# A change to a kernel

A Trainium2 kernel in Tile. Each change is traced through the code before it is run; then its result is given, and at the end why.

## The inputs

From the reference program:

~~~python
D_MODEL = 1024
BATCH = 1
SEQ = 512
DEPTH = 2
RET_HEADS = 4
RET_DK = 128
RET_DV = 256
RET_QK = RET_HEADS * RET_DK
RET_V = RET_HEADS * RET_DV
RET_CHUNK = 128
ROPE_BASE = 10000.0
SB_HEADS = 8
SB_DH = 64
SB_W = SB_HEADS * SB_DH
SB_BLOCK = 128
FF = ((8 * D_MODEL + 3 * 256 - 1) // (3 * 256)) * 256
NORM_EPS = 1e-6
IN_SPLITS = (RET_QK, RET_QK, RET_V, RET_V, SB_W, SB_W, SB_W, D_MODEL, D_MODEL)
IN_COLS = sum(IN_SPLITS)
kernel_name = "hybrid_retention_stickbreaking_gated"
_drawn_inputs = setup_inputs
def setup_inputs(seed: int = 0) -> dict:
    key = jax.random.key(seed)
    ks = jax.random.split(key, 10)
    f32 = jnp.float32
    def w(k, shape, fan_in):
        return jax.random.normal(k, shape, f32) * (fan_in ** -0.5)
    return {
        "x": jax.random.normal(ks[0], (BATCH, SEQ, D_MODEL), f32),
        "norm_mix": 1.0 + 0.02 * jax.random.normal(ks[1], (DEPTH, D_MODEL), f32),
        "w_in": w(ks[2], (DEPTH, D_MODEL, IN_COLS), D_MODEL),
        "w_ret_o": w(ks[3], (DEPTH, RET_V, D_MODEL), RET_V),
        "w_sb_o": w(ks[4], (DEPTH, SB_W, D_MODEL), SB_W),
        "w_out": w(ks[5], (DEPTH, D_MODEL, D_MODEL), D_MODEL),
        "norm_ffn": 1.0 + 0.02 * jax.random.normal(ks[6], (DEPTH, D_MODEL), f32),
        "w_gate_up": w(ks[7], (DEPTH, D_MODEL, 2 * FF), D_MODEL),
        "w_down": w(ks[8], (DEPTH, FF, D_MODEL), FF),
        "norm_final": 1.0 + 0.02 * jax.random.normal(ks[9], (D_MODEL,), f32),
    }
def setup_inputs(seed=0):
    import zlib
    import numpy as np
    out = dict(_drawn_inputs(seed))
    spreads = {}
    factors = {'norm_ffn': 2.759, 'norm_final': 2.853}
    for name, (base, spread) in spreads.items():
        noise = np.random.default_rng([zlib.crc32(name.encode()), seed]).standard_normal(out[name].shape)
        drawn = base * np.exp(spread * noise) if base else spread * noise
        out[name] = __import__('jax').numpy.asarray(drawn.astype(out[name].dtype))
    for name, factor in factors.items():
        out[name] = (out[name] * factor).astype(out[name].dtype)
    return out
~~~

## The kernel

This version passes the check below.

~~~python
from contextlib import ExitStack
import numpy as np
import concourse.bass as bass
import concourse.tile as tile
from concourse import mybir
from concourse._compat import with_exitstack
F32 = mybir.dt.float32
F32R = mybir.dt.float32r
I32 = mybir.dt.int32
BF16 = mybir.dt.bfloat16
AF = mybir.ActivationFunctionType
ALU = mybir.AluOpType
P = 128
D = 1024
T = 512
L = 2
KC = D // P
NT = T // P
RH, DK, DV = 4, 128, 256
SH, SD = 8, 64
FF = 2816
NF = FF // P
EPS = 1e-6
NEG = -1e30
ORDER = "S0 A0 B0 C0 S1 T0 U0+A1 V0+B1 C1 S2 T1 U1+A2 V1+B2 C2 S3 T2 U2+A3 V2+B3 C3 -0 T3 U3 V3"
WARM = 8
DOWN = [(0, 8), (8, 15), (15, 22)]
class Trunk:
    def __init__(self, ctx, tc):
        self.tc, self.nc = tc, tc.nc
        pool = lambda name, bufs, **k: ctx.enter_context(tc.tile_pool(name=name, bufs=bufs, **k))
        self.const = pool("const", 1)
        self.wp = pool("wp", 3)
        self.low = pool("low", 33)
        self.rawp = pool("rawp", 3)
        self.res = pool("res", 1)
        self.sm = pool("sm", 2)
        self.slots = pool("slots", 39)
        self.psg = pool("psg", 4, space=bass.MemoryType.PSUM)
        self.psa = pool("psa", 4, space=bass.MemoryType.PSUM)
    def unit(self, src, n=1024):
        nc = self.nc
        raw = self.rawp.tile([P, 1024], F32, name="raw", tag="raw")
        with self.tc.issue_after(self.last_load):
            nc.sync.dma_start(out=raw[:, :n], in_=src)
        hi = self.wp.tile([P, 1024], F32R, name="whi", tag="whi")
        self.last_hi = nc.scalar.activation(hi[:, :n], raw[:, :n], AF.Copy).ins
        lo = self.wp.tile([P, 1024], F32R, name="wlo", tag="wlo")
        nc.vector.tensor_tensor(out=lo[:, :n], in0=raw[:, :n], in1=hi[:, :n], op=ALU.subtract)
        return hi, lo
    def slot(self, name, dt=F32, low=False):
        return (self.low if low else self.slots).tile([P, T], dt, name=name, tag="low" if low else "slot")
    def bank(self):
        return self.psg.tile([P, T], F32, name="g", tag="g")
    def abank(self):
        return self.psa.tile([P, T], F32, name="a", tag="a")
    def mm3(self, out, ah, al, bh, bl, start, stop):
        mm = self.nc.tensor.matmul
        mm(out, lhsT=ah, rhs=bh, start=start, stop=False)
        mm(out, lhsT=ah, rhs=bl, start=False, stop=False)
        self.last_mm = mm(out, lhsT=al, rhs=bh, start=False, stop=stop).ins
    def feature_tile(self, src, xs, ps=None, first=True, last=True, off=0):
        n = len(xs)
        hi, lo = self.unit(src, n * P) if not isinstance(src, tuple) else src
        if ps is None:
            ps = self.bank()
        for c, (xh, xl) in enumerate(xs):
            s = slice(off + c * P, off + (c + 1) * P)
            self.mm3(ps, hi[:, s], lo[:, s], xh, xl, first and c == 0, last and c == n - 1)
        return ps
    def token_tiles(self, srcs, xs, beside):
        ps = [self.bank() for _ in range(NT)]
        for u, src in enumerate(srcs):
            hi, lo = self.unit(src)
            for t in range(NT):
                for c in range(2):
                    xh, xl = xs[2 * u + c]
                    ts, s = slice(t * P, (t + 1) * P), slice(c * T, (c + 1) * T)
                    first, last = u == 0 and c == 0, u == KC // 2 - 1 and c == 1
                    self.mm3_swapped(ps[t], xh[:, ts], xl[:, ts], hi[:, s], lo[:, s], first, last)
            if u < len(srcs) - 1:
                beside()
        return ps
    def mm3_swapped(self, out, ah, al, bh, bl, start, stop):
        mm = self.nc.tensor.matmul
        mm(out, lhsT=ah, rhs=bh, start=start, stop=False)
        mm(out, lhsT=al, rhs=bh, start=False, stop=False)
        mm(out, lhsT=ah, rhs=bl, start=False, stop=stop)
    def rsqrt(self, v, new, on_act=False):
        nc = self.nc
        a, y = new("rs_a"), new("rs_y")
        yi = y.bitcast(I32)
        nc.vector.tensor_single_scalar(out=yi, in_=v.bitcast(I32), scalar=1, op=ALU.logical_shift_right)
        nc.vector.tensor_scalar(out=yi, in0=yi, scalar1=-1, scalar2=0x5F3759DF, op0=ALU.mult, op1=ALU.add)
        for _ in range(3):
            if on_act:
                nc.scalar.activation(a, y, AF.Square)
            else:
                nc.vector.tensor_tensor(out=a, in0=y, in1=y, op=ALU.mult)
            nc.vector.scalar_tensor_tensor(out=a, in0=a, scalar=-0.5, in1=v, op0=ALU.mult, op1=ALU.mult)
            nc.vector.scalar_tensor_tensor(out=y, in0=a, scalar=1.5, in1=y, op0=ALU.add, op1=ALU.mult)
        return y
    def rms_rows(self, acc, width, on_act=True):
        ps = self.abank()
        for i, part in enumerate(self.split(acc, "acc")):
            self.nc.tensor.matmul(ps, lhsT=self.onesr, rhs=part, start=i == 0, stop=i == 1)
        v = self.slot("rs_v")
        self.nc.vector.tensor_scalar(out=v, in0=ps, scalar1=1.0 / width, scalar2=EPS, op0=ALU.mult, op1=ALU.add)
        return self.rsqrt(v, self.slot, on_act)
    def rms_tokens(self, accs, width, ts=range(NT)):
        n = len(ts)
        ps = self.bank()
        for j, t in enumerate(ts):
            for i, acc in enumerate(accs):
                self.nc.tensor.matmul(ps[:, j : j + 1], lhsT=acc[:, t * P : (t + 1) * P], rhs=self.ones[:, 0:1], start=i == 0, stop=i == len(accs) - 1)
        nc, new = self.nc, lambda name: self.sm.tile([P, NT], F32, name=name, tag=name)[:, :n]
        v, r, a, y = new("rs_v"), new("rs_r"), new("rs_a"), new("rs_y")
        nc.scalar.activation(r, ps[:, :n], AF.Sqrt, bias=self.eps, scale=1.0 / width)
        nc.vector.tensor_scalar(out=v, in0=ps[:, :n], scalar1=1.0 / width, scalar2=EPS, op0=ALU.mult, op1=ALU.add)
        nc.vector.reciprocal(y, r)
        nc.vector.tensor_tensor(out=a, in0=y, in1=y, op=ALU.mult)
        nc.vector.scalar_tensor_tensor(out=a, in0=a, scalar=-0.5, in1=v, op0=ALU.mult, op1=ALU.mult)
        nc.vector.scalar_tensor_tensor(out=y, in0=a, scalar=1.5, in1=y, op0=ALU.add, op1=ALU.mult)
        return y
    def start_norm(self, which):
        self.norm_col = which
        self.acc = None
        self.xs = []
    def feed(self, c, square=True, keep=lambda ins: ins):
        nc, x, g = self.nc, self.x[c], self.norms[:, self.norm_col * KC + c : self.norm_col * KC + c + 1]
        xh = self.slot("xh", F32R, True)
        self.last_feed = keep(nc.scalar.activation(xh, x, AF.Copy, scale=g)).ins
        xl = self.slot("xl", F32R, True)
        keep(nc.vector.scalar_tensor_tensor(out=xl, in0=x, scalar=g, in1=xh, op0=ALU.mult, op1=ALU.subtract))
        self.xs.append((xh, xl))
        if square:
            self.square(c)
    def load_start(self, xT, norms, wq):
        nc, keep = self.nc, self.tc.keep_in_program_order
        keep(nc.scalar.preload_act_table_set("natural_log_exp_and_others"))
        z, ps = self.sm.tile([P, T], BF16, name="zeros", tag="zeros", bufs=1), self.abank()
        nc.vector.memset(z, 0.0)
        for _ in range(WARM):
            nc.tensor.matmul(ps, lhsT=z[:, :P], rhs=z, start=True, stop=True)
        def load(t, src):
            self.last_load = keep(nc.sync.dma_start(out=t, in_=src)).ins
        def part(c, lo, hi):
            raw, (h, l), s = raws[c], self.first[c], slice(lo, hi)
            load(raw[:, s], wq[c][:, s])
            keep(nc.scalar.activation(h[:, s], raw[:, s], AF.Copy))
            keep(nc.vector.tensor_tensor(out=l[:, s], in0=raw[:, s], in1=h[:, s], op=ALU.subtract))
        self.first = [(self.slot("whi", F32R), self.slot("wlo", F32R)) for _ in range(KC)]
        raws = [self.slot("raw") for _ in range(KC)]
        self.start_norm(0)
        nc.scalar.dma_start(out=self.norms, in_=norms)
        part(0, 0, P)
        for c in range(KC):
            load(self.x[c], xT[c * P : (c + 1) * P, :])
            self.feed(c, square=False, keep=keep)
            if c == 0:
                part(0, P, T)
            if c < KC - 1:
                part(c + 1, 0, T)
        with self.tc.issue_after(self.last_feed):
            for c in range(KC):
                self.square(c)
    def first_tiles(self):
        ps = [self.bank() for _ in range(4)]
        for c, ((xh, xl), (hi, lo)) in enumerate(zip(self.xs, self.first)):
            for i in range(4):
                s = slice(i * P, (i + 1) * P)
                self.mm3(ps[i], hi[:, s], lo[:, s], xh, xl, c == 0, c == KC - 1)
        return ps
    def square(self, c):
        nc, x = self.nc, self.x[c]
        if self.acc is None:
            self.acc = self.sm.tile([P, T], F32, name="acc", tag="acc", bufs=1)
            nc.scalar.activation(self.acc, x, AF.Square)
        else:
            sq = self.sm.tile([P, T], F32, name="sq", tag="sq", bufs=2) if self.norm_col else self.slot("sq")
            self.last_square = nc.scalar.activation(sq, x, AF.Square).ins
            nc.gpsimd.tensor_tensor(out=self.acc, in0=self.acc, in1=sq, op=ALU.add)
    def split(self, src, name, low=False):
        nc = self.nc
        h, l = self.slot(name + "_h", F32R, low), self.slot(name + "_l", F32R, low)
        nc.scalar.activation(h, src, AF.Copy)
        nc.vector.tensor_tensor(out=l, in0=src, in1=h, op=ALU.subtract)
        return h, l
    def mixer(self, wf, wt, wsb, wro, wout, tabs, dec):
        nc, xs, slot = self.nc, self.xs, self.slot
        keys = []
        if self.first:
            first, banks = [], self.first_tiles()
            units = [self.unit(wf[12 + i]) for i in range(2)]
            with self.tc.issue_after(self.last_hi), self.tc.issue_after(self.last_square):
                for ps in banks:
                    first.append(slot("sq"))
                    copy = nc.scalar.activation(first[-1], ps, AF.Copy).ins
            keys = [self.feature_tile(units[0], xs)]
            with self.tc.issue_after(copy), self.tc.issue_after(self.last_mm):
                rb = self.rms_rows(self.acc, D, on_act=False)
            keys.append(self.feature_tile(units[1], xs))
        else:
            first = [self.feature_tile(wf[8], xs)]
            rb = self.rms_rows(self.acc, D)
        def scaled(u, name, ps=None):
            ps = ps or self.feature_tile(wf[u], xs)
            t = slot(name)
            self.last_scaled = nc.vector.tensor_tensor(out=t, in0=ps, in1=rb, op=ALU.mult).ins
            return t
        s_q, s_k = [], []
        def queries():
            for i in range(4):
                ps = first[i] if i < len(first) else self.feature_tile(wf[8 + i], xs)
                t = ps if self.first else slot("sq")
                nc.vector.scalar_tensor_tensor(out=t, in0=ps, scalar=SD**-0.5, in1=rb, op0=ALU.mult, op1=ALU.mult)
                s_q.append(t)
        if not self.first:
            queries()
        for i in range(4):
            s_k.append(scaled(12 + i, "sk", keys[i] if i < len(keys) else None))
        if self.first:
            with self.tc.issue_after(self.last_scaled):
                queries()
        self.first = None
        s_v = []
        cosr, sinr = slot("cosr"), slot("sinr")
        for i, t in enumerate((cosr, sinr)):
            nc.scalar.dma_start(out=t, in_=tabs[i])
            nc.vector.tensor_tensor(out=t, in0=t, in1=rb, op=ALU.mult)
        qk = {}
        def rope(which, pr):
            u = which * 4 + pr * 2
            a = self.feature_tile(wf[u], xs)
            beside()
            b = self.feature_tile(wf[u + 1], xs)
            t = [slot("rt") for _ in range(4)]
            for ti, (s, tab) in zip(t, ((a, cosr), (b, sinr), (a, sinr), (b, cosr))):
                nc.vector.tensor_tensor(out=ti, in0=s, in1=tab, op=ALU.mult)
            for j in range(2):
                dst, s = slot("qk"), slice(64 * j, 64 * j + 64)
                nc.vector.tensor_tensor(out=dst[0:64, :], in0=t[0][s, :], in1=t[1][s, :], op=ALU.subtract)
                nc.vector.tensor_tensor(out=dst[64:128, :], in0=t[2][s, :], in1=t[3][s, :], op=ALU.add)
                qk[which, 2 * pr + j] = dst
            beside()
        vc = {}
        def values(half):
            ps = self.token_tiles([wt[half * 4 + i] for i in range(4)], xs, beside)
            for t in range(NT):
                v, (h, l) = slot("v"), (slot("vc_h", F32R, True), slot("vc_l", F32R, True))
                vc[t, half] = h, l
                for j in range(2):
                    c = slice(j * DV, (j + 1) * DV)
                    s = self.sm.tile([P, 1], F32, name="vs", tag="vs")
                    nc.scalar.activation(v[:, c], ps[t][:, c], AF.Copy, scale=ytok[:, t : t + 1], accum_out=s)
                    m = self.sm.tile([P, 1], F32, name="vm", tag="vm")
                    nc.vector.tensor_single_scalar(out=m, in_=s, scalar=-1.0 / DV, op=ALU.mult)
                    nc.scalar.activation(h[:, c], v[:, c], AF.Identity, bias=m)
                    nc.vector.scalar_tensor_tensor(out=l[:, c], in0=v[:, c], scalar=m, in1=h[:, c], op0=ALU.add, op1=ALU.subtract)
        sbx = []
        if self.norm_col:
            self.tc.keep_in_program_order(nc.scalar.preload_act_table_set("natural_log_exp_and_others"))
        ops = {}
        def stacked(pr):
            q, k = s_q[pr], s_k[pr]
            ops[pr] = []
            for j in range(2):
                m, o = slice(64 * j, 64 * j + 64), slice(64 - 64 * j, 128 - 64 * j)
                qq, kk, kl = slot("qq", F32R), slot("kk", F32R), slot("kl", F32R)
                nc.scalar.activation(kk[m, :], k[m, :], AF.Copy)
                nc.scalar.activation(qq[m, :], q[m, :], AF.Copy)
                nc.vector.tensor_tensor(out=qq[o, :], in0=q[m, :], in1=qq[m, :], op=ALU.subtract)
                nc.scalar.activation(kk[o, :], k[m, :], AF.Copy)
                for r in (m, o):
                    nc.vector.tensor_tensor(out=kl[r, :], in0=k[m, :], in1=kk[m, :], op=ALU.subtract)
                ops[pr].append((qq, kk, kl))
        at, cx = {}, {}
        def stick_weights(pr, kind):
            for j in range(2):
                parts = {"A": [(3, 0)], "B": [(2, 0)], "C": [(1, 0), (0, 256)]}[kind]
                n = T if kind == "A" else T - P
                zb = self.abank()
                z = zb[:, :n]
                qq, kk, kl = ops[pr][j]
                for i, o in parts:
                    w, qs = (i + 1) * P, slice(i * P, (i + 1) * P)
                    u = max(w, 2 * P)
                    nc.tensor.matmul(zb[:, o : o + u], lhsT=qq[:, qs], rhs=kk[:, :u], start=True, stop=False, skip_group_check=True)
                    nc.tensor.matmul(zb[:, o : o + u], lhsT=qq[:, qs], rhs=kl[:, :u], start=False, stop=True, skip_group_check=True)
                    cx[pr, j, i] = (kind, j, o)
                w, s = slot("w")[:, :n], slot("z")[:, :n]
                nc.scalar.activation(w, z, AF.Abs)
                nc.scalar.activation(w, w, AF.Exp, scale=-1.0)
                nc.scalar.activation(w, w, AF.Ln, bias=1.0)
                nc.vector.scalar_tensor_tensor(out=w, in0=z, scalar=0.0, in1=w, op0=ALU.max, op1=ALU.add)
                for i, o in parts:
                    e = o + (i + 1) * P
                    keep = self.keep[:, T - (i + 1) * P :]
                    nc.vector.tensor_tensor_scan(out=s[:, o:e][:, ::-1], data0=keep[:, ::-1], data1=w[:, o:e][:, ::-1], initial=NEG, op0=ALU.mult, op1=ALU.subtract)
                nc.vector.tensor_tensor(out=s, in0=z, in1=s, op=ALU.add)
                self.last_exp = nc.scalar.activation(s, s, AF.Exp).ins
                at[pr, kind, j] = s
        place = {}
        def stick_turn(pr, second):
            groups = [("M", [(0, 2, 0), (1, 2, 256)]), ("L0", [(0, 1, 0), (0, 3, 384)]), ("L1", [(1, 1, 0), (1, 3, 384)]), ("K0", [(0, 0, 0)]), ("K1", [(1, 0, 0)])]
            for name, parts in groups[3:] if second else groups[:3]:
                ps, t = self.abank(), slot("at")
                for j, kb, o in parts:
                    for i in range(kb, NT):
                        kind, _, zo = cx[pr, j, i]
                        nc.tensor.transpose(out=ps[:, o + (i - kb) * P : o + (i - kb + 1) * P], in_=at[pr, kind, j][:, zo + kb * P : zo + (kb + 1) * P], identity=self.ident)
                    place[pr, j, kb] = t[:, o : o + (NT - kb) * P]
                if name[0] == "K":
                    nc.vector.tensor_copy(t, ps)
                else:
                    nc.scalar.activation(t, ps, AF.Copy)
        def stick_values(pr):
            o = self.abank()
            for kb in range(NT):
                for j in range(2):
                    h = 2 * pr + j
                    nc.tensor.matmul(o[64 * j : 64 * j + 64, kb * P :], lhsT=s_v[kb][:, h * SD : (h + 1) * SD], rhs=place[pr, j, kb], start=kb == 0, stop=kb == NT - 1)
            sbx.append(self.split(o, "sb"))
        ro, sqs = {}, []
        parts, ret = {}, {}
        def retention_split(h):
            parts[h] = [self.split(qk[i, h], "rqk") for i in range(2)]
        def retention_weights(h):
            q, k = qk[0, h], qk[1, h]
            (qh, ql), (kh, kl) = parts[h]
            at = ret[h] = []
            for j in range(NT):
                n, o = T - j * P, 0 if j < NT - 1 else P
                ps, ks = self.abank()[:, :n], slice(j * P, (j + 1) * P)
                if o:
                    nc.tensor.matmul(ps, lhsT=k[:, ks], rhs=q[:, j * P :], start=True, stop=True)
                else:
                    self.mm3(ps, kh[:, ks], kl[:, ks], qh[:, j * P :], ql[:, j * P :], True, True)
                a, ah, al = slot("sc"), slot("sc_h", F32R), slot("sc_l", F32R)
                nc.vector.tensor_tensor(out=a[:, o : o + n], in0=ps, in1=self.dec[h][:, :n], op=ALU.mult)
                if o:
                    nc.gpsimd.memset(a[:, :o], 0.0)
                ah, al, a = (t[:, : o + n] for t in (ah, al, a))
                nc.scalar.activation(ah, a, AF.Copy)
                nc.vector.tensor_tensor(out=al, in0=a, in1=ah, op=ALU.subtract)
                at.append((T - o - n, ah, al))
        def retention_values(h):
            sq2 = []
            for e in range(2):
                ps = self.abank()
                for j, (o, ah, al) in enumerate(ret[h]):
                    c = slice((h % 2) * DV + e * P, (h % 2) * DV + (e + 1) * P)
                    vh, vl = vc[j, h // 2]
                    self.mm3(ps[:, o:], vh[:, c], vl[:, c], ah, al, j == 0, j == NT - 1)
                o, s = slot("ro"), slot("rsq")
                nc.scalar.activation(o, ps, AF.Copy)
                nc.scalar.activation(s, ps, AF.Square)
                ro[2 * h + e] = o
                sq2.append(s)
            nc.gpsimd.tensor_tensor(out=sq2[0], in0=sq2[0], in1=sq2[1], op=ALU.add)
            sqs.append(sq2[0])
        def pieces():
            for steps in ORDER.split():
                for step in steps.split("+"):
                    kind, pr = step[0], int(step[1])
                    if kind == "S":
                        stacked(pr)
                    elif kind in "TU":
                        stick_turn(pr, kind == "U")
                    elif kind == "V":
                        stick_values(pr)
                    elif kind in "ABC":
                        stick_weights(pr, kind)
                yield
        ytok = self.sm.tile([P, NT], F32, name="ytok", tag="ytok")
        ps = self.abank()
        for t in range(NT):
            nc.tensor.transpose(out=ps[:, t * P : (t + 1) * P], in_=rb[:, t * P : (t + 1) * P], identity=self.ident)
        nc.vector.tensor_copy(ytok, ps[:, ::P])
        todo = pieces()
        beside = lambda: next(todo, None)
        ps = self.token_tiles([wt[8 + i] for i in range(4)], xs, beside)
        for t in range(NT):
            v = slot("sv")
            nc.scalar.activation(v, ps[t], AF.Copy, scale=ytok[:, t : t + 1])
            s_v.append(v)
        beside()
        for which in range(2):
            for pr in range(2):
                rope(which, pr)
        for half in range(2):
            values(half)
            beside()
        retention_split(0)
        self.dec = [slot("dec") for _ in range(RH)]
        for h in range(RH):
            nc.scalar.dma_start(out=self.dec[h], in_=dec[h])
        rg, rbh, retx = [], [], []
        def gate(j):
            s = slot("sig")
            with self.tc.issue_after(self.last_exp):
                nc.scalar.activation(s, rg[j], AF.Sigmoid)
            nc.vector.tensor_tensor(out=ro[j], in0=ro[j], in1=rg[j], op=ALU.mult)
            nc.vector.tensor_tensor(out=s, in0=s, in1=rbh[j // 2], op=ALU.mult)
            nc.vector.tensor_tensor(out=ro[j], in0=ro[j], in1=s, op=ALU.mult)
            retx.append(self.split(ro[j], "rt", True))
        for h in range(RH):
            rg.append(scaled(16 + 2 * h, "rg"))
            beside()
            retention_weights(h)
            if h:
                rbh.append(self.rms_rows(sqs[h - 1], DV))
            rg.append(scaled(17 + 2 * h, "rg"))
            beside()
            retention_values(h)
            if h < RH - 1:
                retention_split(h + 1)
        sbo = []
        def attention_out(i, us):
            t = scaled(32 + i, "gs")
            with self.tc.issue_after(self.last_exp):
                nc.scalar.activation(t, t, AF.Sigmoid)
            ps = self.feature_tile(us, sbx, off=(i % 2) * T)
            nc.vector.tensor_tensor(out=t, in0=ps, in1=t, op=ALU.mult)
            sbo.append(t)
        for i in range(8):
            if i % 2 == 0:
                us = self.unit(wsb[i // 2])
            attention_out(i, us)
            if i == 1:
                rbh.append(self.rms_rows(sqs[3], DV))
            gate(i)
        gr, mx = [], []
        for i in range(8):
            gr.append(scaled(24 + i, "gr"))
            nc.scalar.activation(gr[i], gr[i], AF.Sigmoid)
        for i in range(8):
            g = gr[i]
            ps = self.feature_tile(wro[i], retx)
            nc.vector.tensor_tensor(out=g, in0=ps, in1=g, op=ALU.mult)
            nc.vector.tensor_tensor(out=g, in0=g, in1=sbo[i], op=ALU.add)
            mx.append(self.split(g, "mx", True))
        for i in range(8):
            ps = self.feature_tile(wout[i], mx)
            nc.vector.tensor_tensor(out=self.x[i], in0=self.x[i], in1=ps, op=ALU.add)
            if i == 0:
                self.start_norm(self.norm_col + 1)
            self.feed(i)
    def ffn(self, wgu, wdn, last):
        nc, xs, slot = self.nc, self.xs, self.slot
        ax = []
        for f in range(NF):
            g = self.feature_tile(wgu[2 * f], xs)
            if f == 0:
                rb = self.rms_rows(self.acc, D)
            gs = slot("g")
            nc.vector.tensor_tensor(out=gs, in0=g, in1=rb, op=ALU.mult)
            nc.scalar.activation(gs, gs, AF.Silu)
            u = self.feature_tile(wgu[2 * f + 1], xs)
            us = slot("u")
            nc.vector.tensor_tensor(out=us, in0=u, in1=rb, op=ALU.mult)
            nc.vector.tensor_tensor(out=us, in0=us, in1=gs, op=ALU.mult)
            ax.append(self.split(us, "a", f < 8))
        if last:
            self.tc.keep_in_program_order(nc.scalar.preload_act_table_set("sqrt_and_others"))
        for i in range(KC - 1 if last else KC):
            ps = self.bank()
            for a, b in DOWN:
                self.feature_tile(wdn[i][:, a * P : b * P], ax[a:b], ps, a == 0, b == NF)
            nc.vector.tensor_tensor(out=self.x[i], in0=self.x[i], in1=ps, op=ALU.add)
            if i == 0:
                self.start_norm(self.norm_col + 1)
            if last:
                self.square(i)
                self.final_turn(i)
            else:
                self.feed(i)
        return ax
    def final_turn(self, c, lo=0, hi=T):
        nc = self.nc
        if c == 0:
            self.xt = [[self.slot("xt") for _ in range(2)] for _ in range(NT)]
        if c % 4 == 0:
            self.turned = [self.abank() for _ in range(NT)]
        xg = self.slot("xg")
        nc.scalar.activation(xg[:, lo:hi], self.x[c][:, lo:hi], AF.Copy, scale=self.norms[:, 4 * KC + c : 4 * KC + c + 1])
        for t in range(lo // P, hi // P):
            ps = self.turned[t]
            nc.tensor.transpose(out=ps[:, c % 4 * P : (c % 4 + 1) * P], in_=xg[:, t * P : (t + 1) * P], identity=self.ident)
            if c == 3:
                nc.vector.tensor_copy(self.xt[t][0], ps)
    def finish(self, wdn, ax, out):
        nc, c = self.nc, KC - 1
        units = [self.unit(wdn[c][:, a * P : b * P], (b - a) * P) for a, b in DOWN]
        for lo in (0, T // 2):
            hi = lo + T // 2
            ps = self.bank()[:, : T // 2]
            for (a, b), u in zip(DOWN, units):
                self.feature_tile(u, [(h[:, lo:hi], l[:, lo:hi]) for h, l in ax[a:b]], ps, a == 0, b == NF)
            x = self.x[c][:, lo:hi]
            nc.vector.tensor_tensor(out=x, in0=x, in1=ps, op=ALU.add)
            sq = self.slot("sq7")
            nc.scalar.activation(sq[:, lo:hi], x, AF.Square)
            self.final_turn(c, lo, hi)
            ts = range(lo // P, hi // P)
            y = self.rms_tokens([self.acc, sq], D, ts)
            for j, t in enumerate(ts):
                xt, rows = self.xt[t], slice(t * P, (t + 1) * P)
                nc.vector.tensor_scalar(out=xt[0], in0=xt[0], scalar1=y[:, j : j + 1], scalar2=None, op0=ALU.mult)
                nc.scalar.activation(xt[1], self.turned[t], AF.Copy, scale=y[:, j : j + 1])
                nc.sync.dma_start(out=out[rows, 0:T], in_=xt[0])
                nc.scalar.dma_start(out=out[rows, T:D], in_=xt[1])
    def run(self, xT, norms, tabs, dec, sqr, wq, wf, wt, wsb, wro, wout, wgu, wdn, out):
        nc = self.nc
        c = lambda shape, name, dt=F32: self.const.tile(shape, dt, name=name)
        self.norms = c([P, 5 * KC], "norms")
        self.x = [self.res.tile([P, T], F32, name=f"x{i}") for i in range(KC)]
        self.ident, self.ones = (c([P, P], n) for n in ("ident", "ones"))
        self.load_start(xT, norms, wq)
        for i, t in enumerate((self.ident, self.ones)):
            with self.tc.issue_after(self.last_load):
                nc.sync.dma_start(out=t, in_=sqr[i])
        self.onesr = c([P, P], "onesr", F32R)
        nc.vector.tensor_copy(self.onesr, self.ones)
        self.eps = c([P, 1], "eps")
        nc.gpsimd.memset(self.eps, EPS)
        self.keep = c([P, T], "keep", BF16)
        nc.gpsimd.memset(self.keep, 1.0)
        nc.gpsimd.affine_select(out=self.keep, in_=self.keep, pattern=[[-1, T]], base=T - P - 1, channel_multiplier=1, compare_op=ALU.not_equal, fill=0.0)
        for l in range(L):
            self.mixer(wf[l], wt[l], wsb[l], wro[l], wout[l], tabs, dec)
            ax = self.ffn(wgu[l], wdn[l], l == L - 1)
        self.finish(wdn[L - 1], ax, out)
@with_exitstack
def trunk(ctx, tc, *args):
    Trunk(ctx, tc).run(*args)
def _constants():
    half = DK // 2
    inv = np.float32(1.0) / (10000.0 ** (np.arange(half) / half)).astype(np.float32)
    ang = (inv[:, None] * np.arange(T, dtype=np.float32)[None, :]).astype(np.float64)
    tabs = np.stack([np.tile(f(ang), (2, 1)) for f in (np.cos, np.sin)])
    log_g = np.log1p(-np.exp2(-5.0 - np.arange(RH)))
    diff = np.arange(T)[None, :] - np.arange(P)[:, None]
    dec = np.exp(log_g[:, None, None] * np.maximum(diff, 0)[None]) * (diff >= 0)[None] * DK**-0.5
    sqr = np.stack([np.eye(P), np.ones((P, P))])
    return {k: np.ascontiguousarray(v.astype(np.float32)) for k, v in dict(tabs=tabs, dec=dec, sqr=sqr).items()}
def _columns(w, cols):
    k = w.shape[1] // P
    t = w[:, :, cols].reshape(L, k, P, -1, P)
    return np.ascontiguousarray(t.transpose(0, 3, 2, 1, 4)).reshape(L, -1, P, k * P)
def _rows(w, lo, n):
    t = w[:, :, lo : lo + n].reshape(L, KC // 2, 2, P, n // T, T)
    return np.ascontiguousarray(t.transpose(0, 4, 1, 3, 2, 5)).reshape(L, -1, P, 2 * T)
def kernel(**inputs):
    import concourse.bacc as bacc
    from concourse.bass_utils import run_bass_kernel_spmd
    a = {k: np.asarray(v) for k, v in inputs.items()}
    w_in, wgu = a["w_in"], a["w_gate_up"]
    rope = []
    for base in (0, RH * DK):
        for pr in range(2):
            for half in range(2):
                for h in (2 * pr, 2 * pr + 1):
                    rope += list(range(base + h * DK + half * 64, base + h * DK + half * 64 + 64))
    r = lambda lo, n: list(range(lo, lo + n))
    feat = rope + r(3072, 512) + r(3584, 512) + r(2048, 1024) + r(4608, 1024) + r(5632, 1024)
    gu = [c for f in range(NF) for base in (0, FF) for c in r(base + f * P, P)]
    norms = np.stack([a["norm_mix"][0], a["norm_ffn"][0], a["norm_mix"][1], a["norm_ffn"][1], a["norm_final"]])
    arrays = {
        "xT": np.ascontiguousarray(a["x"][0].T),
        "norms": np.ascontiguousarray(norms.reshape(5, KC, P).transpose(2, 0, 1)).reshape(P, 5 * KC),
        **_constants(),
        "wq": np.ascontiguousarray(w_in[0][:, 3072 : 3072 + T]).reshape(KC, P, T),
        "wf": _columns(w_in, feat),
        "wt": np.concatenate([_rows(w_in, 1024, 1024), _rows(w_in, 4096, 512)], 1),
        "wsb": np.ascontiguousarray(_columns(a["w_sb_o"], r(0, D)).reshape(L, 4, 2, P, T).transpose(0, 1, 3, 2, 4)).reshape(L, 4, P, 2 * T),
        "wro": _columns(a["w_ret_o"], r(0, D)),
        "wout": _columns(a["w_out"], r(0, D)),
        "wgu": _columns(wgu, gu),
        "wdn": _columns(a["w_down"], r(0, D)),
    }
    nc = bacc.Bacc("TRN2", target_bir_lowering=False, num_devices=1)
    args = [nc.dram_tensor(f"in_{k}", v.shape, F32, kind="ExternalInput").ap() for k, v in arrays.items()]
    args.append(nc.dram_tensor("out", (T, D), F32, kind="ExternalOutput").ap())
    with tile.TileContext(nc) as tc:
        trunk(tc, *args)
    res = run_bass_kernel_spmd(nc, [{f"in_{k}": v for k, v in arrays.items()}], core_ids=[0])
    return res.results[0]["out"][None]
~~~

## The check

Each version is built for the chip and then run in the instruction-level simulator with its race detector on. The run must end, and the outputs must be finite and agree with the reference within bounds. A version can fail by a data race, a semaphore race, a deadlock, NaN or inf, wrong values, a read of memory that it has not written, or a refusal by the build. The simulator fills memory that was never written with NaN and refuses most reads of bytes that still belong to an earlier tile. Tile gives a tile its slot at its first write; tiles of one tag take their slots in the order in which the code first writes them, while other ready work may be reordered; a deadlock over slots is found when the kernel is built.

## Change 1, to the kernel above

~~~diff
--- before.py
+++ after.py
@@ -24,7 +24,12 @@
 NEG = -1e30
 ORDER = "S0 A0 B0 C0 S1 T0 U0+A1 V0+B1 C1 S2 T1 U1+A2 V1+B2 C2 S3 T2 U2+A3 V2+B3 C3 -0 T3 U3 V3"
 WARM = 8
-DOWN = [(0, 8), (8, 15), (15, 22)]
+PLAIN = 5
+HALF = NF // 2
+EARLY = 7
+XLOW = 8
+A_LOW = list(range(PLAIN, HALF)) + [18, 19, 20, 21]
+L_LOW = [0, 1, 2] + A_LOW
 class Trunk:
     def __init__(self, ctx, tc):
         self.tc, self.nc = tc, tc.nc
@@ -446,36 +451,220 @@
             if i == 0:
                 self.start_norm(self.norm_col + 1)
             self.feed(i)
+    def add(self, out, a, b, op=ALU.add):
+        return self.tc.keep_in_program_order(self.nc.vector.tensor_tensor(out=out, in0=a, in1=b, op=op))
+    def act(self, out, a, f=AF.Copy):
+        return self.tc.keep_in_program_order(self.nc.scalar.activation(out, a, f))
+    def sub(self, out, a, b):
+        return self.add(out, a, b, ALU.subtract)
+    def raw_unit(self, src):
+        raw = self.rawp.tile([P, 1024], F32, name="raw", tag="raw")
+        self.nc.sync.dma_start(out=raw, in_=src)
+        return raw
+    def pair_weights(self, gate, up):
+        a, b = self.raw_unit(gate), self.raw_unit(up)
+        p, q = slice(0, T), slice(T, 2 * T)
+        wide = lambda: (self.wp.tile([P, 1024], F32R, name="whi", tag="whi"), self.wp.tile([P, 1024], F32R, name="wlo", tag="wlo"))
+        one = lambda n: (self.slot(n + "h", F32R), self.slot(n + "l", F32R))
+        w = {}
+        ah, al = wide()
+        self.act(ah, a)
+        yield w
+        s1 = self.slot("s1")
+        self.add(s1, b[:, p], b[:, q])
+        self.sub(al, a, ah)
+        w["A11"], w["A12"] = ((ah[:, s], al[:, s]) for s in (p, q))
+        h, l = w["A22"] = one("a22")
+        self.act(h, b[:, q])
+        h1, l1 = w["S1"] = one("s1")
+        self.act(h1, s1)
+        self.sub(l, b[:, q], h)
+        self.sub(b[:, p], a[:, p], b[:, p])
+        self.sub(b[:, q], a[:, p], s1)
+        bh, bl = wide()
+        self.act(bh, b)
+        self.add(a[:, q], a[:, q], b[:, q])
+        self.sub(l1, s1, h1)
+        self.sub(bl, b, bh)
+        w["S3"], w["S2"] = ((bh[:, s], bl[:, s]) for s in (p, q))
+        yield
+        h, l = w["S4"] = one("s4")
+        self.act(h, a[:, q])
+        self.sub(l, a[:, q], h)
+        yield
+    def pair_input(self, c, rb):
+        nc, tt = self.nc, self.nc.vector.tensor_tensor
+        h = T // 2
+        p, q = slice(0, h), slice(h, T)
+        b1, b2, u, v = (self.slot(n) for n in ("xn", "xn", "xu", "xv"))
+        for t, k in ((b1, c), (b2, c + 4)):
+            nc.vector.scalar_tensor_tensor(out=t, in0=self.x[k], scalar=self.norms[:, self.norm_col * KC + k : self.norm_col * KC + k + 1], in1=rb, op0=ALU.mult, op1=ALU.mult)
+        tt(out=u[:, p], in0=b1[:, q], in1=b1[:, p], op=ALU.subtract)
+        tt(out=u[:, q], in0=b2[:, q], in1=b1[:, q], op=ALU.subtract)
+        tt(out=v[:, p], in0=u[:, p], in1=b2[:, q], op=ALU.subtract)
+        tt(out=v[:, q], in0=b2[:, p], in1=v[:, p], op=ALU.add)
+        low = lambda: self.xlow.pop() if self.xlow else False
+        if c % 2 == 0:
+            l = low()
+            self.b11 = self.slot("xb_h", F32R, l), self.slot("xb_l", F32R, l)
+        s = slice(c % 2 * h, c % 2 * h + h)
+        hi, lo = (t[:, s] for t in self.b11)
+        nc.scalar.activation(hi, b1[:, p], AF.Copy)
+        tt(out=lo, in0=b1[:, p], in1=hi, op=ALU.subtract)
+        self.xf["B11"].append((hi, lo))
+        for t, names in ((b2, ("B21", "B22")), (u, ("T1", "T3")), (v, ("T2", "T4"))):
+            hi, lo = self.split(t, "xf", low())
+            for name, s in zip(names, (p, q)):
+                self.xf[name].append((hi[:, s], lo[:, s]))
+    def block(self, out, w, x, start):
+        hi, lo = w
+        for c, (xh, xl) in enumerate(self.xf[x]):
+            s = slice(c * P, (c + 1) * P)
+            for k, (l, r) in enumerate(((hi, xh), (lo, xh), (hi, xl))):
+                mm = self.nc.tensor.matmul(out, lhsT=l[:, s], rhs=r, start=start and c == 0 and k == 0, stop=c == 3 and k == 2, skip_group_check=True)
+                if c == 0 and k == 0:
+                    self.tc.keep_in_program_order(mm)
+    def activated(self, u, g, keep=lambda ins: ins):
+        f = len(self.ax)
+        a, hi = self.slot("a", F32, f in A_LOW), self.slot("a_h", F32R, f >= PLAIN)
+        keep(self.nc.vector.tensor_tensor(out=a, in0=u, in1=g, op=ALU.mult))
+        keep(self.nc.scalar.activation(hi, a, AF.Copy))
+        self.ax.append((hi, a))
+    def low_part(self, f):
+        hi, a = self.ax[f]
+        lo = self.slot("a_l", F32R, f in L_LOW)
+        self.sub(lo, a, hi)
+        self.ax[f] = hi, lo
+    def turn(self, prep=None):
+        if self.old:
+            x, zy, t, w = self.old
+            u3 = self.slot("u3")
+            self.act(u3[:, : T // 2], x[:, : T // 2])
+        first = next(prep) if prep else None
+        if self.done:
+            self.activated(*self.done, keep=self.tc.keep_in_program_order)
+        if self.old:
+            self.add(x[:, T // 2 :], zy[:, T // 2 :], u3[:, : T // 2])
+        self.open, self.old, self.done = self.old or self.open, None, None
+        return first
+    def last_products(self):
+        x, zy, t, w = self.open
+        self.block(x[:, : T // 2], w["A22"], "T4", False)
+        yield
+        self.block(zy[:, T // 2 :], w["S4"], "B22", False)
+        self.add(t, zy, t)
+        self.act(t, t, AF.Silu)
+        self.done, self.open = (x, t), None
+        yield
+    def step(self, w, prep, other=lambda: None):
+        p, q = slice(0, T // 2), slice(T // 2, T)
+        nxt = self.turn(prep)
+        behind = self.last_products() if self.open else iter(())
+        x, zy, t = self.bank(), self.abank(), self.slot("pu")
+        self.block(x[:, p], w["A11"], "B11", True)
+        self.act(t[:, p], x[:, p])
+        self.block(zy[:, p], w["A12"], "B21", True)
+        if prep:
+            next(prep)
+        else:
+            other()
+        next(behind, None)
+        self.block(x[:, p], w["S2"], "T2", False)
+        self.act(t[:, q], x[:, p])
+        self.block(zy[:, q], w["S1"], "T1", True)
+        if prep:
+            next(prep)
+        next(behind, None)
+        self.block(x[:, p], w["S3"], "T3", False)
+        self.old = x, zy, t, w
+        return nxt
     def ffn(self, wgu, wdn, last):
         nc, xs, slot = self.nc, self.xs, self.slot
-        ax = []
-        for f in range(NF):
+        self.ax, self.xf, self.xlow = [], {n: [] for n in ("B11", "B21", "B22", "T1", "T2", "T3", "T4")}, XLOW * [True]
+        self.old = self.open = self.done = None
+        weights = lambda f: self.pair_weights(wgu[2 * f], wgu[2 * f + 1])
+        for f in range(PLAIN):
             g = self.feature_tile(wgu[2 * f], xs)
             if f == 0:
                 rb = self.rms_rows(self.acc, D)
+            if f == PLAIN - 1:
+                prep = weights(PLAIN)
+                w = next(prep)
             gs = slot("g")
             nc.vector.tensor_tensor(out=gs, in0=g, in1=rb, op=ALU.mult)
             nc.scalar.activation(gs, gs, AF.Silu)
             u = self.feature_tile(wgu[2 * f + 1], xs)
+            if f == PLAIN - 1:
+                next(prep), next(prep)
             us = slot("u")
             nc.vector.tensor_tensor(out=us, in0=u, in1=rb, op=ALU.mult)
-            nc.vector.tensor_tensor(out=us, in0=us, in1=gs, op=ALU.mult)
-            ax.append(self.split(us, "a", f < 8))
+            self.activated(us, gs)
+            if f < 4:
+                self.pair_input(f, rb)
+        for half in range(2):
+            def lows():
+                self.units = self.down_units(wdn, half, 0)
+                for k in range(EARLY):
+                    self.low_part(half * HALF + k)
+            end = (HALF, NF - 1)[half]
+            for f in range(PLAIN if half == 0 else HALF + 1, end):
+                w = self.step(w, weights(f + 1))
+            self.step(w, None, lows)
+            self.turn()
+            if half == 0:
+                w = self.down(wdn, 0, range(KC), lambda: weights(HALF + 1))
         if last:
             self.tc.keep_in_program_order(nc.scalar.preload_act_table_set("sqrt_and_others"))
-        for i in range(KC - 1 if last else KC):
+        self.down(wdn, 1, range(KC - 1 if last else KC), None, last)
+    def down_units(self, wdn, half, i):
+        f0 = half * HALF
+        return [(a, b, self.unit(wdn[i][:, a * P : b * P], (b - a) * P)) for a, b in ((f0, f0 + 6), (f0 + 6, f0 + HALF))]
+    def down(self, wdn, half, tiles, weights, last=False):
+        nc, f0 = self.nc, half * HALF
+        f1 = f0 + HALF
+        for i in tiles:
             ps = self.bank()
-            for a, b in DOWN:
-                self.feature_tile(wdn[i][:, a * P : b * P], ax[a:b], ps, a == 0, b == NF)
+            units = self.down_units(wdn, half, i) if i else self.units
+            if i == 0:
+                behind = self.last_products() if half else iter(())
+                mm, where = nc.tensor.matmul, {f: (u, slice((f - a) * P, (f - a + 1) * P)) for a, b, u in units for f in range(a, b)}
+                def high(f):
+                    u, s = where[f]
+                    for k in range(2):
+                        mm(ps, lhsT=u[k][:, s], rhs=self.ax[f][0], start=f == f0 and k == 0, stop=False)
+                def low(f):
+                    u, s = where[f]
+                    mm(ps, lhsT=u[0][:, s], rhs=self.ax[f][1], start=False, stop=f == f1 - 1)
+                for f in range(f0 + EARLY, f1 - 1):
+                    self.low_part(f)
+                for f in range(f0, f1 - 1):
+                    if f in (f0 + 4, f0 + 6):
+                        next(behind, None)
+                    high(f)
+                if half:
+                    self.activated(*self.done, keep=self.tc.keep_in_program_order)
+                    self.done = None
+                for f in range(f0, f1 - 1):
+                    low(f)
+                self.low_part(f1 - 1)
+                high(f1 - 1)
+                low(f1 - 1)
+            else:
+                if weights and i == tiles[-1]:
+                    prep = weights()
+                    w = next(prep)
+                    next(prep), next(prep)
+                for a, b, u in units:
+                    self.feature_tile(u, self.ax[a:b], ps, a == f0, b == f1)
             nc.vector.tensor_tensor(out=self.x[i], in0=self.x[i], in1=ps, op=ALU.add)
-            if i == 0:
+            if half and i == 0:
                 self.start_norm(self.norm_col + 1)
-            if last:
+            if half and last:
                 self.square(i)
                 self.final_turn(i)
-            else:
+            elif half:
                 self.feed(i)
-        return ax
+        return w if weights else None
     def final_turn(self, c, lo=0, hi=T):
         nc = self.nc
         if c == 0:
@@ -489,14 +678,14 @@
             nc.tensor.transpose(out=ps[:, c % 4 * P : (c % 4 + 1) * P], in_=xg[:, t * P : (t + 1) * P], identity=self.ident)
             if c == 3:
                 nc.vector.tensor_copy(self.xt[t][0], ps)
-    def finish(self, wdn, ax, out):
+    def finish(self, wdn, out):
         nc, c = self.nc, KC - 1
-        units = [self.unit(wdn[c][:, a * P : b * P], (b - a) * P) for a, b in DOWN]
+        units = self.down_units(wdn, 1, c)
         for lo in (0, T // 2):
             hi = lo + T // 2
             ps = self.bank()[:, : T // 2]
-            for (a, b), u in zip(DOWN, units):
-                self.feature_tile(u, [(h[:, lo:hi], l[:, lo:hi]) for h, l in ax[a:b]], ps, a == 0, b == NF)
+            for a, b, u in units:
+                self.feature_tile(u, [(h[:, lo:hi], l[:, lo:hi]) for h, l in self.ax[a:b]], ps, a == HALF, b == NF)
             x = self.x[c][:, lo:hi]
             nc.vector.tensor_tensor(out=x, in0=x, in1=ps, op=ALU.add)
             sq = self.slot("sq7")
@@ -529,8 +718,8 @@
         nc.gpsimd.affine_select(out=self.keep, in_=self.keep, pattern=[[-1, T]], base=T - P - 1, channel_multiplier=1, compare_op=ALU.not_equal, fill=0.0)
         for l in range(L):
             self.mixer(wf[l], wt[l], wsb[l], wro[l], wout[l], tabs, dec)
-            ax = self.ffn(wgu[l], wdn[l], l == L - 1)
-        self.finish(wdn[L - 1], ax, out)
+            self.ffn(wgu[l], wdn[l], l == L - 1)
+        self.finish(wdn[L - 1], out)
 @with_exitstack
 def trunk(ctx, tc, *args):
     Trunk(ctx, tc).run(*args)
~~~

### Trace

1. Hunks in order.
   - Constants: `PLAIN=5`, `HALF=11`, `EARLY=7`, `XLOW=8`, `A_LOW`, `L_LOW`. No pool size changes: low 33, slot 39, whi and wlo 3 each, raw 3, psg 4, psa 4.
   - `pair_weights`: splits one gate unit and one up unit into seven Winograd operands (wp, rawp, slot).
   - `pair_input`: builds seven input operands from `self.x`, `norms` and `rb` (low, slot).
   - `block`, `activated`, `low_part`, `turn`, `last_products`, `step`: the pipelined pair, on one psg bank and one psa bank.
   - `ffn`, `down_units`, `down`: two halves of 11 chunks, adding into `self.x` twice.
   - `finish` and `run`: `self.ax` replaces `ax`.

2. Algebra, weights. A11 and A12 are the halves of gate `a`, A21 and A22 those of up `b`. `s1` = A21+A22. `b[:, p]` becomes A11-A21 = S3. `b[:, q]` becomes A11-S1 = -S2. `a[:, q]` becomes A12-S2 = S4. Are originals overwritten too early? `h` and `l` of A22 and `al` are issued before those writes, and the overlap is exactly in place. Tile tracks the reads.

3. Algebra, inputs. `u` = (B12-B11, B22-B12) = (T1, T3). `v[:, p]` = T1-B22 = -T2, and `v[:, q]` = B21-T2 = -T4. So "S2"·"T2" is +P6, and A22·"T4" is -P4, which C21 needs. `x[p]` runs P1, then P1+P6, then +P7 = U3; `t` saves P1 and U2. `x[q]` = P5+U3 = C22. The late block makes `x[p]` C21. `zy` = (P2, P5+P3), and adding `t` gives C11 and C12. Gate is `t` and up is `x`, as `activated` uses them. Signs close.

4. Do start flags destroy sums? The Trainium skill's PSUM page says first_mm clears bits over the whole bank, not data. In `zy`, P2 at columns 0-255 is finished when P5 starts at 256 and clears the bits; P2 never accumulates again. S4 adds at 256-511, where P5 set the bits. In `x` only P1 starts. The VectorE write to `x[q]` leaves bits alone, and nothing accumulates there later. The reads of `x[p]` are of finished blocks, and Tile orders accesses to the same bank.

5. Indices, half 0. The plain loop appends ax[0..4]. `range(5, 11)` runs pairs 5..10, and the extra step is pair 11. Step n activates n-2 in `turn`. In step 11, ax[9] appears and `lows` handles 0..6; the following `turn` appends ax[10] and leaves pair 11 open. `down(0)` needs 0..10: low 7..9, then 10. All exist.

6. Half 1. Step 12 finishes pair 11. A middle trip, step 15, activates 13. Steps run through 21, with `lows` on 11..17; `turn` appends 20. In `down(1)`, `next(behind)` fires at f=15 and f=17, setting `done`; `activated` makes ax[21] before `low_part(21)`. `where` maps f=17 to the second unit, offset 0. The group in `ps` starts at high(11), k=0, and stops at low(21). Generator yields are consumed three times each, in `step`, the plain loop and `down`.

7. Is the low tag overfilled? Each true pop gives two tiles: c=0 pops four, c=1 three, c=2 one, so 16 low and 12 ordinary tiles of the 28. With xs at 16 that is 32 of 33. In step 11: 16 + hi 5..9 + a 5..9 = 26; lo 0..2 makes 29; lo5 peaks at 30 and frees a5. Activating 10 gives 31, and lo7 peaks at 32. Half 1: at most 16+9+2 = 27 at `lows`, 29 after 20, 31 after 21, 32 for lo21. The next feed finds 15 and adds 16, giving 31. It fits.

8. Slot tag, tightest at steps 7..10: xf 12, plain hi and a 10, previous A22 and S4 pairs 4, current weights 6, open `t` 1 = 33 after `turn`. New `t` 34; then `s1`, a22h, s1h, a22l, s1l reach 39 of 39. `s1` frees after `l1`, and the A22 block of the open pair frees two before S4 parts are written. Is `u3` a fortieth? Its reader, the `x[q]` add, is before the new `t`. Half 1 has at most seven `a` tiles beside xf, 19 rather than 22. During `down(0)`: 12+5+2+4+1+7 = 31.

9. wp holds two whi per pair. Step n writes the next `ah` as the third; `bh` comes after the A11 and A12 blocks, which free the current one. In step 11, `lows` adds two units beside the B part: three.
   At tile 7 of `down(0)` two units and `ah` fill all three, yet `bh` is written in the code before the units' matmuls. Can this hang? The kept order ties `bh` to other kept ACT work. The matmuls are on TensorE, are not kept, and need the units' parts, which were first written earlier. They are ready, so they may go ahead and release a buffer. The same holds for `bl` on VectorE. raw needs two after the units' raws are read: no cycle.

10. PSUM counts: psg has at most x_n and open x_{n-1} live after `activated` releases x_{n-2}; `down` adds `ps` and rotates. psa has two zy. Pair 11 is held through `down(0)` with its weights A22 and S4 in slots, not in wp.

11. Operands. VectorE takes one PSUM input at most: `zy` with `t`, `x` with `t`, `zy[q]` with `u3`. Writes to PSUM are F32. Matmul operands are all F32R tiles written by ACT or DVE; the F32 `a` is replaced by `lo` before any `low` or `feature_tile`. All instructions start at partition 0.

12. `pair_input` reads `self.x` in the plain loop, before `down(0)` adds into it, and `norm_col` moves only at half 1, i=0. Layer 2 resets the lists. The Silu of pair 21 follows the sqrt table preload; the Trainium skill's ScalarE page says the back end loads a table before each activation that needs one, so this costs time only.

13. Precision: operands are sums of a few terms, and each keeps the three-product split, so the added cancellation stays near fp32 level.

14. No fault was found. The riskiest places are the 39-of-39 slot peak, closed by the `x[q]` add that releases `u3` before `t`, and the tile 7 `bh`, closed by unkept matmuls on TensorE. The forecast is a pass, with some doubt left for the slot margin.

Verdict before the run: it passes the check (chance of passing: 82 in 100).

### Result

The version passed the check. It also gave the right result on a Trainium2 chip.

## Why change 1 passed

A near version deadlocked:

~~~text
DeadlockException: Deadlock detected!
Tile u3_4535 (needed by I-4536, InstActivation from kernel.py::457) is waiting for a slot of tag 'slot' of pool 'slots' (bufs=39); all of that tag's slots are held by a22h_4416, a22h_4479, a22l_4417, a22l_4480, a_4024, a_4121, a_4216, a_4313, a_4437, a_h_4025, a_h_4122, a_h_4217, a_h_4314, a_h_4438, pu_4450, s1h_4482, s1l_4483, s4h_4431, s4h_4519, s4l_4432, s4l_4520, xb_h_4230, xb_l_4231, xf_h_4141, xf_h_4145, xf_h_4234, xf_h_4238, xf_h_4242, xf_h_4329, xf_h_4333, xf_h_4337, xf_l_4142, xf_l_4146, xf_l_4235, xf_l_4239, xf_l_4243, xf_l_4330, xf_l_4334, xf_l_4338.
[cut]
~~~

From that version to this one:

~~~diff
--- before.py
+++ after.py
@@ -28,5 +28,5 @@
 HALF = NF // 2
 EARLY = 7
-XLOW = 5
+XLOW = 8
 A_LOW = list(range(PLAIN, HALF)) + [18, 19, 20, 21]
 L_LOW = [0, 1, 2] + A_LOW
~~~

The easiest break is the `slot` tag (39 buffers), and `XLOW = 8` keeps it right. `low()` then sends 8 of the 14 input pairs, 16 tiles, to the `low` tag, so 12 stay in `slot`. With `XLOW = 5` it is 10 and 18.

The near version's message shows this. Its holders are 18 `xb`/`xf`, 10 `a`/`a_h`, 10 weight tiles (`a22` four, `s4` four, `s1` two) and one `pu`: 39, and `u3` needs a fortieth. None can be freed. The T4 block must follow the `u3` copy out of `x[:, : T // 2]`, and its first matmul is kept ahead of the `S1` block, so `a22h_4416` and `s1h_4482` stay held. The `xf` tiles serve later steps too.

With 8, the same point holds 33, and `u3` makes 34. The later peak, inside the next pair's weights, is 33 + `pu` + `s1`, `a22h`, `s1h`, `a22l`, `s1l` = 39, just fitting. The `low` tag takes the six extra tiles: `xs` 16 + 16 = 32 of 33.

The deciding rule is the slot rule of the check's statement and the message: a first write waits until a holder is released.

The trace in hindsight. The forecast was right. Steps 7 and 8 decided it: 16 low and 12 ordinary tiles, and a 39-of-39 peak, both recounted and correct. One range is false. Step 8 says "tightest at steps 7..10"; step 6 also reaches 33 after `turn` and 39 in the weights, and the near version stopped on `u3` in that step. Step 14 credits the `x[q]` add for the margin but does not name `XLOW`, whose 12 tiles it used. Step 9 rested on the scheduler running unkept matmuls ahead of `bh`; the build now settles that. The result also settles the slot-margin doubt and the precision judgement of step 13 for this check.

To carry over. When a change keeps many tiles live across pipelined steps, add up each tag's holders at every first write, including the first step with an open pair, and do so for both tags when a constant moves tiles between them.
